# Attention start-up: per-head waits in the compressed-branch scores, next-group query projection interleaved between heads, and accumulator clears moved to fixed steps

A Trainium2 kernel in raw Bass, reviewed for correctness before it was run.

## The reference

~~~python
import jax, jax.numpy as jnp
from jax import lax
import numpy as np
D_MODEL = 1024
BATCH = 1
SEQ = 512
DEPTH = 2
N_A_LAYERS = DEPTH // 2
N_B_LAYERS = DEPTH - N_A_LAYERS
CONV_WIDTH = 3
N_HEADS = 16
HEAD_DIM = D_MODEL // N_HEADS
N_KV_HEADS = 4
GQA_GROUP = N_HEADS // N_KV_HEADS
CMP_BLOCK = 32
CMP_STRIDE = 16
CMP_HIDDEN = 4 * HEAD_DIM
SEL_BLOCK = 64
SEL_TOP = 16
WINDOW = 512
Q_BLOCK = 128
N_EXPERTS = 16
N_GROUPS = 4
EXPERTS_PER_GROUP = N_EXPERTS // N_GROUPS
TOP_K = 2
D_FF_EXPERT = D_MODEL // 2
ALPHA = (2 * DEPTH) ** 0.25
BETA = (8 * DEPTH) ** -0.25
LN_EPS = 1e-5
NEG = -1e30
FORCE = 1e9
kernel_name = "hybrid_shortconv_nsa_yoco_moe"
def layer_norm(x, g, b):
    xf = x.astype(jnp.float32)
    mu = jnp.mean(xf, -1, keepdims=True)
    var = jnp.mean(jnp.square(xf - mu), -1, keepdims=True)
    y = (xf - mu) * lax.rsqrt(var + LN_EPS)
    return (y * g.astype(jnp.float32) + b.astype(jnp.float32)).astype(x.dtype)
def masked_softmax(s, mask, axis):
    s = jnp.where(mask, s, NEG)
    m = jnp.max(s, axis=axis, keepdims=True)
    e = jnp.where(mask, jnp.exp(s - m), 0.0)
    return e / jnp.maximum(jnp.sum(e, axis=axis, keepdims=True), 1e-30)
def short_conv_mixer(u, w_in, conv_w, conv_b, w_out):
    bch = u @ w_in
    b_gate, c_gate, h = jnp.split(bch, 3, axis=-1)
    z = c_gate * h
    z = lax.conv_general_dilated(
        z, conv_w[:, None, :], window_strides=(1,),
        padding=[(CONV_WIDTH - 1, 0)],
        dimension_numbers=("NWC", "WIO", "NWC"),
        feature_group_count=D_MODEL) + conv_b
    return (b_gate * z) @ w_out
def nsa_shared_kv(s, w_kv, cmp_pe, cmp_w1, cmp_b1, cmp_w2, cmp_b2):
    B, S, _ = s.shape
    kv = (s @ w_kv).reshape(B, S, 6, N_KV_HEADS, HEAD_DIM)
    kv = jnp.transpose(kv, (2, 0, 3, 1, 4))
    k_c, v_c, k_s, v_s, k_w, v_w = kv[0], kv[1], kv[2], kv[3], kv[4], kv[5]
    n_cmp = (S - CMP_BLOCK) // CMP_STRIDE + 1
    idx = jnp.arange(n_cmp)[:, None] * CMP_STRIDE + jnp.arange(CMP_BLOCK)[None, :]
    def compress(t, i):
        blocks = t[:, :, idx] + cmp_pe[i]
        flat = blocks.reshape(B, N_KV_HEADS, n_cmp, CMP_BLOCK * HEAD_DIM)
        hdn = jax.nn.gelu(flat @ cmp_w1[i] + cmp_b1[i])
        return hdn @ cmp_w2[i] + cmp_b2[i]
    kc = compress(k_c, 0)
    vc = compress(v_c, 1)
    n_sel = S // SEL_BLOCK
    ks = k_s.reshape(B, N_KV_HEADS, n_sel, SEL_BLOCK, HEAD_DIM)
    vs = v_s.reshape(B, N_KV_HEADS, n_sel, SEL_BLOCK, HEAD_DIM)
    pad = ((0, 0), (0, 0), (WINDOW, 0), (0, 0))
    kw = jnp.pad(k_w, pad)
    vw = jnp.pad(v_w, pad)
    return kc, vc, ks, vs, kw, vw
def nsa_mixer(u, w_qg, b_g, w_o, kc, vc, ks, vs, kw, vw):
    B, S, _ = u.shape
    f32 = jnp.float32
    qg = u @ w_qg
    q = qg[..., :N_HEADS * HEAD_DIM].reshape(B, S, N_KV_HEADS, GQA_GROUP, HEAD_DIM)
    q = jnp.transpose(q, (0, 2, 3, 1, 4)) * (HEAD_DIM ** -0.5)
    g = jax.nn.sigmoid((qg[..., N_HEADS * HEAD_DIM:] + b_g).astype(f32))
    g = jnp.transpose(g.reshape(B, S, N_KV_HEADS, GQA_GROUP, 3), (0, 2, 3, 1, 4))
    n_cmp = kc.shape[2]
    n_sel = ks.shape[2]
    cmp_start = jnp.arange(n_cmp) * CMP_STRIDE
    cmp_end = cmp_start + CMP_BLOCK - 1
    sel_start = jnp.arange(n_sel) * SEL_BLOCK
    overlap = jnp.clip(
        jnp.minimum(cmp_start[:, None] + CMP_BLOCK, sel_start[None, :] + SEL_BLOCK)
        - jnp.maximum(cmp_start[:, None], sel_start[None, :]), 0, None).astype(f32) / CMP_BLOCK
    n_top = min(SEL_TOP, n_sel)
    bi = jnp.arange(B)[:, None, None, None]
    hi = jnp.arange(N_KV_HEADS)[None, :, None, None]
    jsel = jnp.arange(n_sel)
    def block(i):
        s0 = i * Q_BLOCK
        qb = lax.dynamic_slice_in_dim(q, s0, Q_BLOCK, axis=3)
        gb = lax.dynamic_slice_in_dim(g, s0, Q_BLOCK, axis=3)
        t = s0 + jnp.arange(Q_BLOCK)
        sc = jnp.einsum("bhgqd,bhnd->bhgqn", qb, kc).astype(f32)
        pc = masked_softmax(sc, cmp_end[None, :] <= t[:, None], -1)
        o_c = jnp.einsum("bhgqn,bhnd->bhgqd", pc.astype(vc.dtype), vc)
        imp = jnp.einsum("bhgqn,nj->bhqj", pc, overlap)
        cur = t // SEL_BLOCK
        allowed = jsel[None, :] <= cur[:, None]
        forced = (jsel[None, :] == 0) | (jsel[None, :] == cur[:, None]) | (jsel[None, :] == cur[:, None] - 1)
        score = jnp.where(forced & allowed, FORCE, jnp.where(allowed, imp, NEG))
        top_val, top_idx = lax.top_k(score, n_top)
        sel_ok = top_val > 0.5 * NEG
        kg = ks[bi, hi, top_idx]
        vg = vs[bi, hi, top_idx]
        kpos = top_idx[..., None] * SEL_BLOCK + jnp.arange(SEL_BLOCK)
        ms = sel_ok[..., None] & (kpos <= t[None, None, :, None, None])
        ssel = jnp.einsum("bhgqd,bhqnkd->bhgqnk", qb, kg).astype(f32)
        ps = masked_softmax(ssel, ms[:, :, None], (-2, -1))
        o_s = jnp.einsum("bhgqnk,bhqnkd->bhgqd", ps.astype(vg.dtype), vg)
        kwb = lax.dynamic_slice_in_dim(kw, s0, WINDOW + Q_BLOCK, axis=2)
        vwb = lax.dynamic_slice_in_dim(vw, s0, WINDOW + Q_BLOCK, axis=2)
        wpos = s0 - WINDOW + jnp.arange(WINDOW + Q_BLOCK)
        mw = (wpos[None, :] <= t[:, None]) & (wpos[None, :] > t[:, None] - WINDOW) & (wpos[None, :] >= 0)
        sw = jnp.einsum("bhgqd,bhkd->bhgqk", qb, kwb).astype(f32)
        pw = masked_softmax(sw, mw, -1)
        o_w = jnp.einsum("bhgqk,bhkd->bhgqd", pw.astype(vwb.dtype), vwb)
        o = gb[..., 0:1] * o_c + gb[..., 1:2] * o_s + gb[..., 2:3] * o_w
        return o.astype(u.dtype)
    o = lax.map(block, jnp.arange(S // Q_BLOCK))
    o = jnp.transpose(o, (1, 0, 4, 2, 3, 5)).reshape(B, S, N_HEADS * HEAD_DIM)
    return o @ w_o
def grouped_moe(u, router_w, router_bias, w_gu, w_down):
    B, S, D = u.shape
    f32 = jnp.float32
    tok = u.reshape(-1, D)
    aff = jax.nn.softmax((tok @ router_w).astype(f32), axis=-1)
    biased = aff + router_bias.astype(f32)
    grp_score = lax.top_k(biased.reshape(-1, N_GROUPS, EXPERTS_PER_GROUP), TOP_K)[0].sum(-1)
    best = jnp.argmax(grp_score, axis=-1)
    in_grp = (jnp.arange(N_EXPERTS) // EXPERTS_PER_GROUP)[None, :] == best[:, None]
    _, idx = lax.top_k(jnp.where(in_grp, biased, NEG), TOP_K)
    w = jnp.take_along_axis(aff, idx, axis=-1)
    w = w / jnp.sum(w, -1, keepdims=True)
    comb = jnp.sum(jax.nn.one_hot(idx, N_EXPERTS, dtype=f32) * w[..., None], axis=-2)
    out = jnp.zeros_like(tok)
    for e in range(N_EXPERTS):
        gate, up = jnp.split(tok @ w_gu[e], 2, axis=-1)
        out = out + comb[:, e:e + 1].astype(tok.dtype) * ((jax.nn.silu(gate) * up) @ w_down[e])
    return out.reshape(B, S, D)
def setup_inputs(seed: int = 0) -> dict:
    key = jax.random.key(seed)
    ks = jax.random.split(key, 24)
    f32 = jnp.float32
    D = D_MODEL
    nrm = lambda k, shape, s: jax.random.normal(k, shape, f32) * s
    gate_pattern = jnp.repeat(jnp.array([0.0, 0.0, 1.0, 0.0, 0.0, 1.0], f32), D)
    return {
        "x": nrm(ks[0], (BATCH, SEQ, D), 1.0),
        "c": nrm(ks[1], (BATCH, D), 1.0),
        "ada_w": nrm(ks[2], (DEPTH, D, 6 * D), 0.1 * D ** -0.5),
        "ada_b": gate_pattern[None, :] + nrm(ks[3], (DEPTH, 6 * D), 0.02),
        "ln_g": 1.0 + nrm(ks[4], (DEPTH, 2, D), 0.02),
        "ln_b": nrm(ks[5], (DEPTH, 2, D), 0.02),
        "conv_w_in": nrm(ks[6], (N_A_LAYERS, D, 3 * D), D ** -0.5),
        "conv_w": nrm(ks[7], (N_A_LAYERS, CONV_WIDTH, D), CONV_WIDTH ** -0.5),
        "conv_b": nrm(ks[8], (N_A_LAYERS, D), 0.02),
        "conv_w_out": nrm(ks[9], (N_A_LAYERS, D, D), BETA * D ** -0.5),
        "w_kv": nrm(ks[10], (D, 6 * N_KV_HEADS * HEAD_DIM), D ** -0.5),
        "cmp_pe": nrm(ks[11], (2, CMP_BLOCK, HEAD_DIM), 0.02),
        "cmp_w1": nrm(ks[12], (2, CMP_BLOCK * HEAD_DIM, CMP_HIDDEN), (CMP_BLOCK * HEAD_DIM) ** -0.5),
        "cmp_b1": nrm(ks[13], (2, CMP_HIDDEN), 0.02),
        "cmp_w2": nrm(ks[14], (2, CMP_HIDDEN, HEAD_DIM), CMP_HIDDEN ** -0.5),
        "cmp_b2": nrm(ks[15], (2, HEAD_DIM), 0.02),
        "w_qg": nrm(ks[16], (N_B_LAYERS, D, N_HEADS * HEAD_DIM + 3 * N_HEADS), D ** -0.5),
        "b_g": nrm(ks[17], (N_B_LAYERS, 3 * N_HEADS), 0.02),
        "w_o": nrm(ks[18], (N_B_LAYERS, N_HEADS * HEAD_DIM, D), BETA * (N_HEADS * HEAD_DIM) ** -0.5),
        "router_w": nrm(ks[19], (D, N_EXPERTS), D ** -0.5),
        "router_bias": nrm(ks[20], (N_EXPERTS,), 0.01),
        "w_gu": nrm(ks[21], (DEPTH, N_EXPERTS, D, 2 * D_FF_EXPERT), D ** -0.5),
        "w_down": nrm(ks[22], (DEPTH, N_EXPERTS, D_FF_EXPERT, D), BETA * D_FF_EXPERT ** -0.5),
    }
def reference(x, c, ada_w, ada_b, ln_g, ln_b, conv_w_in, conv_w, conv_b, conv_w_out,
              w_kv, cmp_pe, cmp_w1, cmp_b1, cmp_w2, cmp_b2, w_qg, b_g, w_o,
              router_w, router_bias, w_gu, w_down):
    mod = jnp.einsum("bd,lde->lbe", jax.nn.silu(c), ada_w) + ada_b[:, None, :]
    shared = None
    for l in range(DEPTH):
        sh1, sc1, g1, sh2, sc2, g2 = jnp.split(mod[l][:, None, :], 6, axis=-1)
        u = x * (1.0 + sc1) + sh1
        if l < N_A_LAYERS:
            y = short_conv_mixer(u, conv_w_in[l], conv_w[l], conv_b[l], conv_w_out[l])
        else:
            if l == N_A_LAYERS:
                shared = nsa_shared_kv(x, w_kv, cmp_pe, cmp_w1, cmp_b1, cmp_w2, cmp_b2)
            lb = l - N_A_LAYERS
            y = nsa_mixer(u, w_qg[lb], b_g[lb], w_o[lb], *shared)
        x = layer_norm(ALPHA * x + g1 * y, ln_g[l, 0], ln_b[l, 0])
        u = x * (1.0 + sc2) + sh2
        y = grouped_moe(u, router_w, router_bias, w_gu[l], w_down[l])
        x = layer_norm(ALPHA * x + g2 * y, ln_g[l, 1], ln_b[l, 1])
    return x
_drawn_inputs = setup_inputs
def setup_inputs(seed=0):
    import zlib
    import numpy as np
    out = dict(_drawn_inputs(seed))
    spreads = {}
    factors = {'cmp_pe': 13.681, 'cmp_b1': 5.288, 'cmp_b2': 4.704, 'b_g': 26.675}
    for name, (base, spread) in spreads.items():
        noise = np.random.default_rng([zlib.crc32(name.encode()), seed]).standard_normal(out[name].shape)
        drawn = base * np.exp(spread * noise) if base else spread * noise
        out[name] = __import__('jax').numpy.asarray(drawn.astype(out[name].dtype))
    for name, factor in factors.items():
        out[name] = (out[name] * factor).astype(out[name].dtype)
    return out
~~~

## The kernel before

This version passed the check below.

Parts that the change does not touch are left out, as marked.

~~~python
from contextlib import ExitStack
import concourse.bass as bass
from concourse import mybir
F32 = mybir.dt.float32
F32R = mybir.dt.float32r
BF16 = mybir.dt.bfloat16
U32 = mybir.dt.uint32
ALU = mybir.AluOpType
ACT = mybir.ActivationFunctionType
AX_X = mybir.AxisListType.X
P = 128
BANK = 512
D = 1024
SEQ = 512
DEPTH = 2
KD = D // P
TT = SEQ // P
NH, HD, NKV = 16, 64, 4
GQA = NH // NKV
NCMP, CMP_STRIDE, CMP_BLOCK = 31, 16, 32
NE, NG, EPG, FF = 16, 4, 4, 512
ALPHA = (2 * DEPTH) ** 0.25
LN_EPS = 1e-5
NEG = -1e30
LEAST = 2.0 ** -125
BLK = 2048
NRAW = 6
NSPLIT = 3
NADA = 4
CAP = 128
LIMIT = CAP
EBLK = 6
SH1, SC1, G1, SH2, SC2, G2 = range(6)
C_CW, C_CB, C_B1, C_B2, C_PE, C_PES, C_AB = 0, 24, 32, 36, 45, 77, 109
def hybrid_trunk(nc, x, c, ada_w, ada_b, ln_g, ln_b, conv_w_in, conv_w, conv_b, conv_w_out,
# ... lines 36 to 43 left out
    cmp1 = [cmp_w1[i].rearrange("(k p) n -> p k n", p=P)[:, 8 * kh:8 * kh + 8, :]
            for i in range(2) for kh in range(2)]
    qw = [w_qg[0].rearrange("(k p) n -> p k n", p=P)[:, :, g * 2 * P:(g + 1) * 2 * P] for g in range(NKV)]
    ow = [cols4(w_o[0], kh, n * BANK) for n in range(2) for kh in range(2)]
    B_CONV = 0
    B_COUT = B_CONV + len(conv_in)
    B_MOE = [B_COUT + len(conv_out), 0]
    B_KV = B_MOE[0] + NE * EBLK
    B_KVG = [B_KV, B_KV + 2, B_KV + 6]
    B_CMP = [B_KV + 4, B_KV + 8]
    B_Q = B_KV + len(kv) + len(cmp1)
    B_O = B_Q + len(qw)
    B_MOE[1] = B_O + len(ow)
    B_END = B_MOE[1] + NE * EBLK
    def shape_block(ap, src):
        return ap.rearrange("p (k n) -> p k n", n=src.shape[2])
    with ExitStack() as ctx:
# ... lines 61 to 72 left out
        def sem(name):
            return ctx.enter_context(nc.semaphore(name))
# ... lines 75 to 88 left out
        KB = 1024
# ... lines 90 to 138 left out
        bank = [ctx.enter_context(nc.psum_tensor(f"bank{i}", [P, BANK], F32)) for i in range(3)]
        turned2 = ctx.enter_context(nc.psum_tensor("bank34", [P, 2 * BANK], F32))
        bank += [turned2[:, r * BANK:(r + 1) * BANK] for r in range(2)]
        bank += [ctx.enter_context(nc.psum_tensor("bank5", [P, BANK], F32))]
        turned4 = ctx.enter_context(nc.psum_tensor("bank67", [P, 2 * BANK], F32))
# ... lines 144 to 163 left out
        ROW_SLOT = {("mod", SC1): 1, ("mod", SH1): 2, ("g", 0): 1, ("b", 0): 2, ("mod", G1): 0,
                    ("mod", G2): 0}
        mod_order = [(l, v) for l in range(DEPTH) for v in (SC1, SH1, G1, SC2, SH2, G2)]
        R = {k: i for i, k in enumerate(row_plan)}
# ... lines 168 to 216 left out
        N_SMALL = 9
# ... lines 218 to 238 left out
        N_CONST = 6
        FOLD_MADE = 4
        class AdaPass:
            def __init__(self, j0, j1, ring, accs, bias, row_, n_ring, n_acc):
                self.j0, self.j1, self.ring, self.accs, self.bias, self.row = j0, j1, ring, accs, bias, row_
                self.n_ring, self.n_acc = n_ring, n_acc
                n = j1 - j0
                self.loaded = [Count(f"ada{j0}_in{i}", 16 * n * KD // n_ring) for i in range(n_ring)]
                self.cleared = Count("ada_cleared", n if bias is None else 1)
                self.bias_in, self.mac = Count(f"ada{j0}_bias_in", 16 * n), Count("ada_mac", n * KD)
                self.summed, self.row_made, self.stored = (Count("mod_sum", n), Count("mod_row", 2 * n),
                                                           Count("mod_stored", 16 * n))
# ... lines 251 to 255 left out
        PRO_BANK = ((3, 2), (7, 7))
# ... lines 257 to 331 left out
        ada_a = AdaPass(2, 8, ada, acc, bias0, modrow, NADA, 2)
        ada_b2 = AdaPass(8, 12, ada2, acc2, None, acc2, NADA, 4)
        def ada_loads(pool, s, j):
            l, v = mod_order[j]
            n = j - s.j0
            if s.bias is None:
                pool.wait_ge(*s.cleared.at(n + 1))
# ... lines 339 to 349 left out
        def mod_store(pool, s, j):
            pool.wait_ge(*s.row_made.at(2 * (j - s.j0 + 1)))
            row_ap = s.row[0:1, (j - s.j0) % s.n_acc, :] if s.bias is None else s.row[0:1, :]
            pool.dma_start(scratch["mods"][j:j + 1, :], row_ap).then_inc(s.stored.sem, 16)
        def mod_stored(pool, j):
            s = ada_a if j < ada_a.j1 else ada_b2
            pool.wait_ge(*s.stored.at(16 * (j - s.j0 + 1 if j < ada_a.j1 else 4)))
        def row_load(pool, key):
            kind, l, v = key
            if kind == "mod":
                j = mod_order.index((l, v))
                mod_stored(pool, j)
                src = scratch["mods"][j, :]
            else:
                src = (ln_g if kind == "g" else ln_b)[l, v]
            if row_count(key):
                pool.wait_ge(row_used[row_slot(key)], row_count(key))
            pool.dma_start(row(key), src.partition_broadcast(P)).then_inc(row_in[row_slot(key)], 16)
        def ada_clear(dve, s, n):
            if n >= s.n_acc:
                dve.wait_ge(*s.stored.at(16 * (n - s.n_acc + 1)))
            nc.vector.memset(s.accs[:, n % s.n_acc, :], 0.0).then_inc(s.cleared.sem, 1)
        def ada_macs(dve, s, t0, n):
            for t in range(t0, min(t0 + n, (s.j1 - s.j0) * KD)):
                j, k = t // KD, t % KD
                dve.wait_ge(*s.loaded[t % s.n_ring].at(16 * (t // s.n_ring + 1)))
                if k == 0 and s.bias is None and j + 1 < s.j1 - s.j0:
                    ada_clear(dve, s, j + 1)
                if k == 0:
                    dve.wait_ge(*s.bias_in.at(16 * (j + 1)))
                    if s.bias is not None and j >= s.n_acc:
                        dve.wait_ge(*s.summed.at(j - s.n_acc + 1))
                    if s.bias is not None and j == 0:
                        dve.wait_ge(*pro_cols.at(4))
                if t:
                    dve.wait_ge(*s.mac.at(t))
                a = s.accs[:, j % s.n_acc, :]
                nc.vector.scalar_tensor_tensor(out=a, in0=s.ring[:, t % s.n_ring, :], scalar=silu_c[:, k:k + 1],
                                               in1=a if k or s.bias is None else s.bias[:], op0=ALU.mult,
                                               op1=ALU.add).then_inc(s.mac.sem, 1)
        def mac_half_dve(dve, s, t, h):
            j, k = t // KD, t % KD
            if h == 0:
                dve.wait_ge(*s.loaded[t % s.n_ring].at(16 * (t // s.n_ring + 1)))
                if k == 0:
                    if j + 1 < s.j1 - s.j0:
                        ada_clear(dve, s, j + 1)
                    dve.wait_ge(*s.bias_in.at(16 * (j + 1)))
                if t:
                    dve.wait_ge(*s.mac.at(t))
            c_ = slice(h * BANK, (h + 1) * BANK)
            a = s.accs[:, j % s.n_acc, c_]
            m = nc.vector.scalar_tensor_tensor(out=a, in0=s.ring[:, t % s.n_ring, c_], scalar=silu_c[:, k:k + 1], in1=a,
                                               op0=ALU.mult, op1=ALU.add)
            if h == 1:
                m.then_inc(s.mac.sem, 1)
        def mod_sums(pe, s, j, banks):
            n = j - s.j0
            pe.wait_ge(*s.mac.at((n + 1) * KD))
            if n >= 1:
                pe.wait_ge(*s.row_made.at(2 * n))
            for h in range(2):
                m = nc.tensor.matmul(banks[h][0:1, :], ones_col[:, 0:1],
                                     s.accs[:, n % s.n_acc, h * BANK:(h + 1) * BANK], start=True, stop=True)
            m.then_inc(s.summed.sem, 1)
        def mod_rows(act, s, j, banks):
            n = j - s.j0
            act.wait_ge(*s.summed.at(n + 1))
            if n >= 1:
                act.wait_ge(*s.stored.at(16 * n))
            dst = s.row[0:1, n % s.n_acc, :] if s.bias is None else s.row[0:1, :]
            for h in range(2):
                nc.scalar.activation(dst[:, h * BANK:(h + 1) * BANK], banks[h][0:1, :],
                                     ACT.Copy).then_inc(s.row_made.sem, 1)
        class Turn:
            def __init__(self, ready=None, banks=(4, 5, 6, 7), split=True):
                self.banks = banks
                self.ready = ready or Count("turn_ready", TT)
                self.turned = Count("turn_turned", 2 * TT)
                self.hi, self.lo = Count("turn_hi", 2 * TT), Count("turn_lo", 2 * TT * split)
        def turn_pe_rows(pe, s, src, i):
            pe.wait_ge(*s.ready.at(i + 1))
            if i >= 2:
                pe.wait_ge(*s.lo.at(2 * i - 2))
            for k in range(KD):
                for r in range(2):
# ... lines 436 to 632 left out
        N_CIN = len(conv_in)
        MACS = (0, 0, 6, 4, 4, 4, 6, 6, 6, 4, 2, 2)
        MACS_LAST = (5, 9)
        SUM_AT = {5: 2, 7: 3, 8: 4, 10: 5}
        def conv_bank(g, m):
            return bank[4 + m if g == 1 else m]
        def conv_product(eng, g, m):
            if m < 3:
                eng.wait_ge(conv_mm, 3 * g + m + 1)
            else:
                eng.wait_ge(blk_used, conv_order.index((g, 1)) + 1)
        def conv_pe(pe):
            for b in range(N_CIN):
# ... lines 646 to 824 left out
        def front_rows_pool(pool, s):
# ... lines 826 to 828 left out
            row_load(pool, ("b", l, 0))
            mod_stored(pool, mod_order.index((l, SC2)))
            pool.dma_start(us[:, 1, :], scratch["mods"][mod_order.index((l, SC2)), :].partition_broadcast(P)
                           ).then_inc(s.pre_in.sem, 16)
        def front_pool(pool, s):
            l = s.l
            mod_stored(pool, mod_order.index((l, SH2)))
            pool.dma_start(brow[:], scratch["mods"][mod_order.index((l, SH2)), :].partition_broadcast(P)
                           ).then_inc(s.pre_in.sem, 16)
            for i, src in enumerate((scratch["mods"][mod_order.index((l, SC2)), :],
                                     scratch["mods"][mod_order.index((l, SH2)), :], ln_g[l, 0], ln_b[l, 0],
                                     ln_g[l, 1], ln_b[l, 1])):
                pool.dma_start(mod_r[KD * i:KD * (i + 1), :], src.rearrange("(k p) -> k p", p=P)).then_inc(s.pre_in.sem, 16)
# ... lines 842 to 850 left out
        POOL_ROWS = 2
# ... lines 852 to 870 left out
        PAIRS = NE // 2
# ... lines 872 to 921 left out
        IN_HALVES = ("xg_turned", "sg_made", "h_made", "h_turned", "ht_hi_made", "ht_lo_made")
# ... lines 923 to 998 left out
        def route_dve(dve, s):
            def go(ins):
                link(dve, dve_n, dve_step, ins)
            V = nc.vector
# ... lines 1003 to 1034 left out
        def picks_dve(dve, s):
            def go(ins):
                link(dve, dve_n, dve_step, ins)
            V = nc.vector
# ... lines 1039 to 1043 left out
        def counts_dve(dve, s):
            def go(ins):
                link(dve, dve_n, dve_step, ins)
            V = nc.vector
# ... lines 1048 to 1074 left out
        def pass_dve(dve, s):
            def go(ins):
                link(dve, dve_n, dve_step, ins)
            V = nc.vector
# ... lines 1079 to 1084 left out
        def far_dve(dve, s):
            def go(ins):
                link(dve, dve_n, dve_step, ins)
            V = nc.vector
# ... lines 1089 to 1242 left out
        HALF = FF // 2
# ... lines 1244 to 1446 left out
        OVER_STEPS = 6 + 2 * TT
# ... lines 1448 to 1513 left out
        def over_dve(dve, s):
# ... lines 1515 to 1517 left out
            V = nc.vector
# ... lines 1519 to 1666 left out
        END_BANKS = ((0, 1), (2, 3), (6, 7), (4, 5))
# ... lines 1668 to 1745 left out
        SEL, WIN = 0, 1
        HC = 2
        NC4 = NKV * NCMP
        VW = HD
        vsw = at("vsw", [P, 2, TT, NKV, VW], F32, S0)
        S1 = S0 + (2 * TT * NKV * VW * 4 + 31) // 32 * 32
        NF = NC4 + 1
        fl_lo = at("fl_lo", [P, 16, NF], F32R, S1 + 8 * KB)
# ... lines 1754 to 1756 left out
        craw = at("craw", [P, HC * P], F32, S1 + 7 * KB)
        q2 = at("q2", [P, 2, GQA, SEQ], F32R, S1)
        vo0 = at("vo0", [P, 2, SEQ], F32R, S1 + 16 * KB)
        prob = at("prob", [P, 3, SEQ], F32, S1 + 20 * KB)
        prob_t = at("prob_t", [P, 3, SEQ], F32, S1 + 26 * KB)
        k2 = at("k2", [P, NKV, 4, SEQ], F32R, V0)
        vo = at("vo", [P, NKV, 4, SEQ], F32R, V0)
        w2 = at("w2", [P, 2, HC, HD], F32, S1)
        h1 = at("h1", [P, 2, HC, NC4], F32, S1 + KB)
# ... lines 1766 to 1771 left out
        def anew(name, shape, dt=F32):
# ... lines 1773 to 1777 left out
            return at(name, shape, dt, here)
        kc2_hi = anew("kc2_hi", [P, NKV, 32], F32R)
        kc2_lo = anew("kc2_lo", [P, NKV, 32], F32R)
        causal = anew("causal", [P, SEQ], BF16)
        causal_c = anew("causal_c", [P, TT, 32], BF16)
        gates = anew("gates", [P, TT, NH, 3])
        bg = at("bg", [P, 3 * NH], F32, C0)
        has_c = at("has_c", [P, 1], F32, C0 + 192)
        vc = anew("vc", [P, NKV, HD])
        snm = at("snm", [P, 4, 2], F32, C0 + 224)
        cmax = at("cmax", [P, TT, GQA], F32, C0 + 256)
        asum = at("asum", [P, 4, 2], F32, C0 + 320)
        rsum = at("rsum", [P, 4, 2], F32, C0 + 352)
        assert aat[0] <= A0 + 4 * KB
        vcz = at("vcz", [P, NKV, GQA, HD], F32, A0 + 4 * KB)
        prob_c = at("prob_c", [P, TT, GQA, 32], F32, A0 + 8 * KB)
        prob_ct = at("prob_ct", [P, SEQ], F32, A0 + 10 * KB)
        vb2 = at("vb2", [P, HD], F32, S1 + 3 * KB + 512)
# ... lines 1796 to 1803 left out
        gate_copied, gate_turned = sem("gate_copied"), sem("gate_turned")
        q_mm, q_hi, q_lo = sem("q_mm"), sem("q_hi"), sem("q_lo")
        x_saved = sem("x_saved")
        def kv_first_pe(pe):
# ... lines 1808 to 1889 left out
        def k_copies(sp, g):
            sp.wait_ge(kv_klo, 2 * g)
            for part in range(2):
                for h in range(2):
                    for o in range(2):
                        sp.dma_start(k2[o * HD:(o + 1) * HD, h:NKV:2, 2 * part + g - 1, :].bitcast(F32),
                                     kst[h * HD:(h + 1) * HD, 2 * part:2 * part + 2, :].bitcast(F32)).then_inc(k_in.sem, 16)
        def v_dve(dve, g):
# ... lines 1898 to 1905 left out
        FL_OPS = 17
        FL_PARTS = [(h, half, q) for h in range(NKV) for half in range(2) for q in range(2)]
# ... lines 1908 to 1969 left out
        def compress_out_pe(pe, i):
# ... lines 1971 to 1978 left out
            else:
                for h in range(NKV):
                    for hc in range(HC):
                        mm = nc.tensor.matmul(bank[3][0:NCMP, h * HD:(h + 1) * HD],
# ... lines 1983 to 2007 left out
        def vc_dve(dve):
            dve.wait_ge(kc_mm, 2)
            nc.vector.tensor_tensor(vc[0:NCMP, :, :], bank[3][0:NCMP, 0:NKV * HD].rearrange("p (h d) -> p h d", d=HD),
                                    bc(vb2[0:NCMP, :], [NCMP, NKV, HD], 1), ALU.add).then_inc(kc_made, 1)
        SCALE = HD ** -0.5
        def gate_pe(pe):
# ... lines 2014 to 2019 left out
        def q_pe(pe):
            pe.wait_ge(kv_klo, 4)
            for c_ in range(2):
# ... lines 2023 to 2029 left out
                for k in range(KD):
                    q_part_pe(pe, 0, c_, k)
        def q_bank(g, c_):
            return bank[7] if g else bank[c_]
        def q_part_pe(pe, g, c_, k):
            b = B_Q + g
            if k == 0:
# ... lines 2037 to 2039 left out
                elif g:
                    pe.wait_ge(q_lo, 4 * g + 2 * c_)
                if g >= 2 and c_ == 0:
                    pe.wait_ge(*ada_b2.row_made.at(2 * (g - 1)))
            cols = slice(2 * k * P + c_ * P, 2 * k * P + (c_ + 1) * P)
            m = mm3(q_bank(g, c_)[:], w_hi[:, b % NSPLIT, cols], w_lo[:, b % NRAW, cols], u_hi[:, k, :], u_lo[:, k, :],
# ... lines 2046 to 2057 left out
        def q_heads_dve(dve, g, c_):
            for h in range(2):
                dve.wait_ge(q_hi, 4 * g + 2 * c_ + h + 1)
                part, other = slice(h * HD, (h + 1) * HD), slice((1 - h) * HD, (2 - h) * HD)
                nc.vector.scalar_tensor_tensor(out=q2[other, g % 2, 2 * c_ + h, :], in0=q_bank(g, c_)[part, :],
                                               scalar=SCALE, in1=q2[part, g % 2, 2 * c_ + h, :].bitcast(F32),
                                               op0=ALU.mult, op1=ALU.subtract).then_inc(q_lo, 1)
        def wg_act(act):
            act.wait_ge(wg_in, 16)
# ... lines 2067 to 2079 left out
        def q_dve(dve):
            dve.wait_ge(gate_turned, 1)
            dve.wait_ge(att_in, 16 * 3)
            nc.vector.tensor_tensor(gates[:].rearrange("p i h j -> p i (h j)"),
                                    bank[7][:, 0:TT * 48].rearrange("p (i n) -> p i n", n=48),
                                    bc(bg[:], [P, TT, 48], 1), ALU.add).then_inc(gate_sum, 1)
            dve.wait_ge(x_saved, 16 * TT)
            dve.wait_ge(*turn_q.turned.at(2 * TT))
            ada_clear(dve, ada_b2, 0)
            dve.wait_ge(gate_sig, 1)
            dve.wait_ge(att_const, 8)
            nc.vector.tensor_scalar(gates[:, 0, :, 0:1], gates[:, 0, :, 0:1], has_c[:, 0:1], None, ALU.mult
                                    ).then_inc(gate_made, 1)
            q_heads_dve(dve, 0, 0)
            q_heads_dve(dve, 0, 1)
        NUG = 1 + 5 * GQA
        NU = NKV * NUG
        NSG = 1 + 5 * GQA // 2
        NS = NKV * NSG
        PIECES = (((SEL, 3, 0),), ((WIN, 3, 0),), ((SEL, 1, 0), (WIN, 1, 2 * P)),
                  ((SEL, 0, 0), (SEL, 2, P)), ((WIN, 0, 0), (WIN, 2, P)))
        (att_s, att_nm, att_exp, att_rec, att_sc, att_t, att_tc, att_v, att_oh, att_olo, half_sum) = (
            sem("att_" + n) for n in ("s", "nm", "exp", "rec", "sc", "t", "tc", "v", "oh", "olo", "half"))
        attc_sub, vcz_made = sem("attc_sub"), sem("vcz_made")
        def unit(u):
            g, j = divmod(u, NUG)
            step = (j - 1) // 2
            return g, step // 5 * 2 + (j - 1) % 2, step % 5, u - g - 1
        def is_cmp(u):
            return u % NUG == 0
        def units_of(s):
            g, j = divmod(s, NSG)
            return [NUG * g] if j == 0 else [NUG * g + 2 * j - 1, NUG * g + 2 * j]
        def scores_pe(pe, u):
            g, hh_, kind, n = unit(u)
            o = bank[u % 3]
            if u >= 3:
                pe.wait_ge(att_exp, u - 2)
            if is_cmp(u):
                pe.wait_ge(q_lo, 4 * (g + 1))
                nc.tensor.matmul(o[:], identb[:], causal_c[:].unsqueeze(2).to_broadcast([P, TT, GQA, 32]), start=True,
                                 stop=False, skip_group_check=True)
                for i in range(TT):
                    for h in range(GQA):
                        o_ = o[:, (i * GQA + h) * 32:(i * GQA + h + 1) * 32]
                        q = q2[:, g % 2, h, i * P:(i + 1) * P]
                        nc.tensor.matmul(o_, q, kc2_hi[:, g, :], start=False, stop=False, skip_group_check=True)
                        m = nc.tensor.matmul(o_, q, kc2_lo[:, g, :], start=False, stop=(i == TT - 1 and h == GQA - 1),
                                             skip_group_check=True)
            else:
                for br, i, c0 in PIECES[kind]:
                    w = (i + 1) * P
                    q = q2[:, g % 2, hh_, i * P:(i + 1) * P]
                    nc.tensor.matmul(o[:, c0:c0 + w], q, k2[:, g, br, 0:w], start=True, stop=False)
                    m = nc.tensor.matmul(o[:, c0:c0 + w], q, k2[:, g, 2 + br, 0:w], start=False, stop=True)
            m.then_inc(att_s, 1)
        def turn_pe_unit(pe, u):
            g, hh_, kind, n = unit(u)
            if is_cmp(u) or hh_ % 2 == 0:
                after(pe, att_tc, u)
            pe.wait_ge(att_sc, u + 1)
            for k in range(TT):
                if is_cmp(u):
                    m = nc.tensor.transpose(bank[3][:, k * P:(k + 1) * P],
                                            prob_c[:, k, :, :].rearrange("p h n -> p (h n)"), ident[:])
                    continue
                for r in range(2):
                    rows_ = slice(r * HD, (r + 1) * HD)
                    c0 = (hh_ % 2 * TT + k) * HD
                    m = nc.tensor.transpose(bank[3 + r][:, c0:c0 + HD], prob[rows_, n % 3, k * P:(k + 1) * P],
                                            ident[rows_, rows_])
            m.then_inc(att_t, 1)
        def values_pe(pe, us_):
            g, hh_, kind, n = unit(us_[0])
            pair = 2 * g + hh_ // 2
            o = bank[5 + pair % 2]
            pe.wait_ge(att_tc, us_[1] + 1)
            if kind == 0:
                if pair >= 2:
                    pe.wait_ge(att_olo, pair - 1)
                for x in range(2):
                    nc.tensor.matmul(o[x * HD:(x + 1) * HD, :], vcz[:, g, hh_ + x, :], prob_ct[:], start=True, stop=False,
                                     skip_group_check=True)
            for q, (br, i, c0) in enumerate(PIECES[kind]):
                for k in range(i + 1):
                    for x in range(2):
                        m = nc.tensor.matmul(o[x * HD:(x + 1) * HD, i * P:(i + 1) * P], vsw[:, br, k, g, :],
                                             prob_t[:, (n + x) % 3, c0 + k * P:c0 + (k + 1) * P], start=False,
                                             stop=(kind == 4 and q == 1 and k == i), skip_group_check=True)
            m.then_inc(att_v, 1)
        def v_chunk(k, part):
            return vo0[:, part, :] if k == 0 else vo[:, (k - 1) // 2, (k - 1) % 2 * 2 + part, :]
        def o_hi_act(act, pair):
            act.wait_ge(att_v, 5 * pair + 5)
            nc.scalar.activation(v_chunk(pair, 0), bank[5 + pair % 2][:], ACT.Copy).then_inc(att_oh, 1)
        def o_lo_dve(dve, pair):
            dve.wait_ge(att_oh, pair + 1)
            nc.vector.tensor_tensor(v_chunk(pair, 1), bank[5 + pair % 2][:], v_chunk(pair, 0).bitcast(F32), ALU.subtract
                                    ).then_inc(att_olo, 1)
        def pair_ended(s):
            if 0 <= s < NS and s % NSG in (5, 10):
                return [2 * (s // NSG) + s % NSG // 10]
            return []
        MOD_STEPS = (NSG - 1, 2 * NSG - 1, 3 * NSG - 1, 3 * NSG + 1)
        TAIL_STEP = 3 * NSG + 2
        O_STEPS = (36, 38, 40)
        EARLY_TILE = 40
        def mod_sum_pe(pe, n):
            pe.wait_ge(*ada_b2.mac.at((n + 1) * KD))
            pe.wait_ge(q_lo, min(4 * (n + 2), NH))
            if n:
                pe.wait_ge(*ada_b2.row_made.at(2 * n))
            for h in range(2):
                m = nc.tensor.matmul(bank[7][32 * h:32 * h + 1, :], ones_col[:, 0:1],
                                     acc2[:, n, h * BANK:(h + 1) * BANK], start=True, stop=True, skip_group_check=True)
            m.then_inc(half_sum, 1)
        def mod_sum_act(act, n):
            act.wait_ge(half_sum, n + 1)
            for h in range(2):
                nc.scalar.activation(acc2[0:1, n, h * BANK:(h + 1) * BANK], bank[7][32 * h:32 * h + 1, :], ACT.Copy
                                     ).then_inc(ada_b2.row_made.sem, 1)
            mod_store(act, ada_b2, 8 + n)
        wo = Proj("wo", B_O, (0, 1, 2, 7, 3, 4, 5, 6))
        def out_tile_pe(pe, n, kh, i):
            b = B_O + 2 * n + kh
            if i == 0:
                pe.wait_ge(lo_done, b + 1)
            if n == 0 and kh == 0:
                if i == 3:
                    pe.wait_ge(lo_done, b + 1)
                    pe.wait_ge(*ada_b2.row_made.at(8))
                else:
                    pe.wait_ge(att_exp, NU)
            if n == 1 and kh == 0 and i == 0:
                pe.wait_ge(att_tc, NU)
                cols_pe(pe, moes[1])
            if n == 1 and kh == 0 and i == TT - 1:
                pe.wait_ge(*moes[1].pre.at(1))
            o = bank[wo.banks[4 * n + i]]
            wh = w_hi[:, b % NSPLIT, :].rearrange("p (k n) -> p k n", k=4)
            wl = w_lo[:, b % NRAW, :].rearrange("p (k n) -> p k n", k=4)
            t = slice(i * P, (i + 1) * P)
            for kk in range(4):
                k = 4 * kh + kk
                if n == 0 and i == (0 if kh else 3):
                    pe.wait_ge(att_olo, k + 1)
                m = mm3(o[:], v_chunk(k, 0)[:, t], v_chunk(k, 1)[:, t], wh[:, kk, :], wl[:, kk, :],
                        start=(k == 0), stop=(k == KD - 1))
            if i == (TT - 1 if n or kh else TT - 2):
                m.then_inc(blk_used, 1)
            elif kh == 1:
                m.then_inc(wo.mm.sem, 1)
        def attention_pe(pe):
            pe.wait_ge(att_const, 8)
            pe.wait_ge(kv_v, 8)
            pe.wait_ge(*k_in.at(16 * 16))
            pe.wait_ge(vcz_made, 1 + GQA)
            for s in range(NS):
                g, j = divmod(s, NSG)
                q_parts = [2 * (j % 5) + k for k in range(2)] if g + 1 < NKV and j % 5 != 4 and j < 9 else []
                for u in units_of(s):
                    scores_pe(pe, u)
                if s >= TAIL_STEP:
                    for u in units_of(s - 1):
                        turn_pe_unit(pe, u)
                if s >= 2 and (s - 2) % NSG:
                    values_pe(pe, units_of(s - 2))
                if 1 <= s < TAIL_STEP:
                    for u in units_of(s - 1):
                        turn_pe_unit(pe, u)
                for k in q_parts:
                    q_part_pe(pe, g + 1, j // 5, k)
                if s in MOD_STEPS:
                    mod_sum_pe(pe, MOD_STEPS.index(s))
                if s == EARLY_TILE:
                    out_tile_pe(pe, 0, 0, 3)
            out_tile_pe(pe, 0, 0, 0)
            for u in units_of(NS - 1):
                turn_pe_unit(pe, u)
            values_pe(pe, units_of(NS - 2))
            out_tile_pe(pe, 0, 0, 1)
            values_pe(pe, units_of(NS - 1))
            out_tile_pe(pe, 0, 0, 2)
            for n, kh in ((0, 1), (1, 0), (1, 1)):
                for i in range(TT):
                    out_tile_pe(pe, n, kh, i)
        def exp_act(act, u):
            g, hh_, kind, n = unit(u)
            if is_cmp(u):
                act.wait_ge(attc_sub, g + 1)
                nc.scalar.activation(prob_c[:], prob_c[:], ACT.Exp).then_inc(att_exp, 1)
                return
            act.wait_ge(att_nm, u - g)
            if n >= 3:
                act.wait_ge(att_t, n - 3 + 1 + (n - 3) // (NUG - 1) + 1)
            for q, (br, i, c0) in enumerate(PIECES[kind]):
                w = (i + 1) * P
                m = nc.scalar.activation(prob[:, n % 3, c0:c0 + w], bank[u % 3][:, c0:c0 + w], ACT.Exp,
                                         bias=snm[:, u % 4, q:q + 1], scale=-1.0, accum_out=asum[:, u % 4, q:q + 1])
            m.then_inc(att_exp, 1)
        def probs_act(act, u):
            g, hh_, kind, n = unit(u)
            act.wait_ge(att_t, u + 1 if is_cmp(u) else u + 2 - hh_ % 2)
            if is_cmp(u):
                if g >= 1:
                    act.wait_ge(att_v, 5 * (2 * g - 1) + 1)
                dst, src = prob_ct[:], bank[3]
            else:
                if n >= 3:
                    act.wait_ge(att_v, (n - 3) // 2 + 1)
                dst = prob_t[:, n % 3, :].rearrange("p (k r q) -> p k r q", k=TT, r=2)
                src = turned2[:].rearrange("p (r x k q) -> p x k r q", r=2, x=2, k=TT)[:, hh_ % 2, :, :, :]
            nc.scalar.activation(dst, src, ACT.Copy).then_inc(att_tc, 1)
        def attention_act(act):
            for s in range(NS + 3):
                g, j = divmod(s, NSG)
                if g + 1 < NKV and j in (4, 9):
                    q_heads_act(act, g + 1, j // 5)
                if s < NS:
# ... lines 2299 to 2305 left out
                if s in MOD_STEPS:
                    mod_sum_act(act, MOD_STEPS.index(s))
                if s in O_STEPS:
                    split_hi(act, B_O + O_STEPS.index(s))
        def max_dve(dve, u):
            g, hh_, kind, n = unit(u)
            dve.wait_ge(att_s, u + 1)
            o = bank[u % 3]
            if is_cmp(u):
                s_ = o[:].rearrange("p (i h n) -> p i h n", h=GQA, n=32)
                if g >= 1:
                    dve.wait_ge(att_t, u - NUG + 1)
                link(dve, dve_n, dve_step, nc.vector.tensor_reduce(cmax[:], s_, AX_X, ALU.max))
                nc.vector.tensor_tensor(prob_c[:], s_, bc(cmax[:], [P, TT, GQA, 32], 3), ALU.subtract
                                        ).then_inc(attc_sub, 1)
                return
            for q, (br, i, c0) in enumerate(PIECES[kind]):
                w = (i + 1) * P
                m = nc.vector.tensor_tensor_reduce(out=o[:, c0:c0 + w], in0=o[:, c0:c0 + w], in1=causal[:, SEQ - w:],
                                                   scale=-1.0, scalar=-NEG, op0=ALU.add, op1=ALU.min,
                                                   accum_out=snm[:, u % 4, q:q + 1])
            m.then_inc(att_nm, 1)
        def recip_dve(dve, u):
            g, hh_, kind, n = unit(u)
            dve.wait_ge(att_exp, u + 1)
            if is_cmp(u):
                link(dve, dve_n, dve_step, nc.vector.tensor_reduce(cmax[:], prob_c[:], AX_X, ALU.add))
                link(dve, dve_n, dve_step, nc.vector.reciprocal(cmax[:], cmax[:]))
                nc.vector.tensor_tensor(cmax[:], cmax[:], gates[:, :, GQA * g:GQA * (g + 1), 0], ALU.mult
                                        ).then_inc(att_rec, 1)
            else:
                q = len(PIECES[kind])
                nc.vector.reciprocal(rsum[:, u % 4, 0:q], asum[:, u % 4, 0:q]).then_inc(att_rec, 1)
        def attention_dve(dve):
            dve.wait_ge(gate_made, 1)
            for s in range(NS + 3):
                g, j = divmod(s, NSG)
                if s < NS:
                    for u in units_of(s):
                        max_dve(dve, u)
                    for h, u in enumerate(units_of(s)):
                        if s < 4 * KD:
                            mac_half_dve(dve, ada_b2, s, h)
                        recip_dve(dve, u)
                    if s < 4 * KD and j == 0:
                        mac_half_dve(dve, ada_b2, s, 1)
                if g + 1 < NKV and j in (4, 9):
                    q_heads_dve(dve, g + 1, j // 5)
                if s == 1:
                    split_lo(dve, B_Q + 3)
                if s - 1 in O_STEPS:
                    split_lo(dve, B_O + O_STEPS.index(s - 1))
                for pair in pair_ended(s - 2):
                    o_lo_dve(dve, pair)
        def scale_pool(pool, u):
            g, hh_, kind, n = unit(u)
            pool.wait_ge(att_rec, u + 1)
            if is_cmp(u):
                m = nc.gpsimd.tensor_tensor(prob_c[:], prob_c[:], bc(cmax[:], [P, TT, GQA, 32], 3), ALU.mult)
            else:
                for q, (br, i, c0) in enumerate(PIECES[kind]):
                    part = prob[:, n % 3, c0:c0 + (i + 1) * P]
                    gate = gates[:, i, GQA * g + hh_, 1 + br:2 + br]
                    m = nc.gpsimd.tensor_scalar(part, part, rsum[:, u % 4, q:q + 1], gate, ALU.mult, ALU.mult)
            m.then_inc(att_sc, 1)
        def attention_pool(pool):
            pool.wait_ge(*turn_q.ready.at(TT))
            nc.gpsimd.memset(vcz[:], 0.0).then_inc(vcz_made, 1)
            pool.wait_ge(vcz_made, 1)
            pool.wait_ge(kc_made, 3)
            for r in range(GQA):
                nc.gpsimd.tensor_copy(vcz[32 * r:32 * r + NCMP, :, r, :], vc[0:NCMP, :, :]).then_inc(vcz_made, 1)
            for u in range(NU):
                scale_pool(pool, u)
        def att_pe(pe):
            kv_pe(pe, 0)
            kv_pe(pe, 1)
            compress_pe(pe, 0, 0)
            compress_pe(pe, 0, 1)
            kv_pe(pe, 2)
            pe.wait_ge(fl_lo_made, 2 * FL_OPS)
            turn_pe_rows(pe, turn_q, xt[:, 0, :], 0)
            pe.wait_ge(kv_v, 6)
            turn_pe_rows(pe, turn_q, xt[:, 1, :], 1)
            compress_pe(pe, 1, 0)
            turn_pe_rows(pe, turn_q, xt[:, 2, :], 2)
# ... lines 2392 to 2488 left out
        def att_sp(sp):
# ... lines 2490 to 2505 left out
            for j in range(8, 12):
                ada_loads(sp, ada_b2, j)
            sp.wait_ge(*ada_b2.mac.at(4 * KD))
            for b in range(4):
                load_block(sp, B_O + b, ow[b])
            sp.wait_ge(*ada_b2.stored.at(16 * 4))
            for i in range(TT):
                sp.dma_start(xt[:, i, :], scratch["x"][i * P:(i + 1) * P, :]).then_inc(x_back, 16)
# ... lines 2514 to 2629 left out
_INS = ['x', 'c', 'ada_w', 'ada_b', 'ln_g', 'ln_b', 'conv_w_in', 'conv_w', 'conv_b', 'conv_w_out', 'w_kv', 'cmp_pe',
        'cmp_w1', 'cmp_b1', 'cmp_w2', 'cmp_b2', 'w_qg', 'b_g', 'w_o', 'router_w', 'router_bias', 'w_gu', 'w_down']
def kernel(**inputs):
# ... lines 2633 to 2637 left out
    for name in _INS:
        a = _np.ascontiguousarray(inputs[name])
        arrays[f"in_{name}_dram"] = a
        args.append(nc.dram_tensor(f"in_{name}_dram", a.shape, F32, kind="ExternalInput").ap())
    out = nc.dram_tensor("out_0_dram", (1, SEQ, D), F32, kind="ExternalOutput").ap()
    scratch = {name: nc.dram_tensor(f"scratch_{name}", shape, F32, kind="Internal").ap() for name, shape in
# ... lines 2644 to 2649 left out
~~~

## The change

The change shortens the PE stall at the start of each key/value group. The compressed-branch scores now go head by head, each head waiting only for its own query rows, and three slices of the next group's query projection run on PE between the heads. The remaining slices are respread over later steps by a table. On DVE, the clears of the modulation accumulators leave the first step of each row and move to steps 1, 9 and 17.

~~~diff
--- before.py
+++ after.py
@@ -391,10 +391,8 @@
             j, k = t // KD, t % KD
             if h == 0:
                 dve.wait_ge(*s.loaded[t % s.n_ring].at(16 * (t // s.n_ring + 1)))
                 if k == 0:
-                    if j + 1 < s.j1 - s.j0:
-                        ada_clear(dve, s, j + 1)
                     dve.wait_ge(*s.bias_in.at(16 * (j + 1)))
                 if t:
                     dve.wait_ge(*s.mac.at(t))
             c_ = slice(h * BANK, (h + 1) * BANK)
@@ -2115,18 +2113,20 @@
             o = bank[u % 3]
             if u >= 3:
                 pe.wait_ge(att_exp, u - 2)
             if is_cmp(u):
-                pe.wait_ge(q_lo, 4 * (g + 1))
                 nc.tensor.matmul(o[:], identb[:], causal_c[:].unsqueeze(2).to_broadcast([P, TT, GQA, 32]), start=True,
                                  stop=False, skip_group_check=True)
-                for i in range(TT):
-                    for h in range(GQA):
+                for h in range(GQA):
+                    pe.wait_ge(q_lo, 4 * g + h + 1)
+                    for i in range(TT):
                         o_ = o[:, (i * GQA + h) * 32:(i * GQA + h + 1) * 32]
                         q = q2[:, g % 2, h, i * P:(i + 1) * P]
                         nc.tensor.matmul(o_, q, kc2_hi[:, g, :], start=False, stop=False, skip_group_check=True)
                         m = nc.tensor.matmul(o_, q, kc2_lo[:, g, :], start=False, stop=(i == TT - 1 and h == GQA - 1),
                                              skip_group_check=True)
+                    if g + 1 < NKV and h < GQA - 1:
+                        q_part_pe(pe, g + 1, 0, h)
             else:
                 for br, i, c0 in PIECES[kind]:
                     w = (i + 1) * P
                     q = q2[:, g % 2, hh_, i * P:(i + 1) * P]
@@ -2179,8 +2179,9 @@
         def pair_ended(s):
             if 0 <= s < NS and s % NSG in (5, 10):
                 return [2 * (s // NSG) + s % NSG // 10]
             return []
+        CLEAR_STEPS = (1, KD + 1, 2 * KD + 1)
         MOD_STEPS = (NSG - 1, 2 * NSG - 1, 3 * NSG - 1, 3 * NSG + 1)
         TAIL_STEP = 3 * NSG + 2
         O_STEPS = (36, 38, 40)
         EARLY_TILE = 40
@@ -2228,28 +2229,33 @@
             if i == (TT - 1 if n or kh else TT - 2):
                 m.then_inc(blk_used, 1)
             elif kh == 1:
                 m.then_inc(wo.mm.sem, 1)
+        Q_PARTS = {1: (3, 4, 5), 2: (6,), 3: (7,), 5: (0, 1), 6: (2, 3), 7: (4, 5), 8: (6, 7)}
         def attention_pe(pe):
             pe.wait_ge(att_const, 8)
             pe.wait_ge(kv_v, 8)
             pe.wait_ge(*k_in.at(16 * 16))
             pe.wait_ge(vcz_made, 1 + GQA)
             for s in range(NS):
                 g, j = divmod(s, NSG)
-                q_parts = [2 * (j % 5) + k for k in range(2)] if g + 1 < NKV and j % 5 != 4 and j < 9 else []
+                q_parts = Q_PARTS.get(j, ()) if g + 1 < NKV else ()
                 for u in units_of(s):
                     scores_pe(pe, u)
                 if s >= TAIL_STEP:
                     for u in units_of(s - 1):
                         turn_pe_unit(pe, u)
                 if s >= 2 and (s - 2) % NSG:
                     values_pe(pe, units_of(s - 2))
+                if j == 1:
+                    for k in q_parts:
+                        q_part_pe(pe, g + 1, 0, k)
                 if 1 <= s < TAIL_STEP:
                     for u in units_of(s - 1):
                         turn_pe_unit(pe, u)
-                for k in q_parts:
-                    q_part_pe(pe, g + 1, j // 5, k)
+                if j > 1:
+                    for k in q_parts:
+                        q_part_pe(pe, g + 1, j // 5, k)
                 if s in MOD_STEPS:
                     mod_sum_pe(pe, MOD_STEPS.index(s))
                 if s == EARLY_TILE:
                     out_tile_pe(pe, 0, 0, 3)
@@ -2348,8 +2354,10 @@
                             mac_half_dve(dve, ada_b2, s, h)
                         recip_dve(dve, u)
                     if s < 4 * KD and j == 0:
                         mac_half_dve(dve, ada_b2, s, 1)
+                    if s in CLEAR_STEPS:
+                        ada_clear(dve, ada_b2, 1 + CLEAR_STEPS.index(s))
                 if g + 1 < NKV and j in (4, 9):
                     q_heads_dve(dve, g + 1, j // 5)
                 if s == 1:
                     split_lo(dve, B_Q + 3)
~~~

## The check

The check is the build for the chip, then a run in the instruction-level simulator with its race detector on. The run must end, and the outputs must be finite and agree with the reference within bounds. The ways it can end:

A. it passes
B. a data race: two accesses to the same memory (SBUF, PSUM or DRAM) that nothing orders, a PSUM bank conflict among them
C. a semaphore race: a wait that different increments can meet, or an increment or clear that is not ordered with a wait and can change what the wait sees
D. deadlock or hang: instructions wait on each other for ever, whether the build finds the cycle, the simulator stops, or the run times out
E. NaN or inf turns up in an output or on the way
F. wrong values: finite, but they differ from the reference by more than the check allows
G. a read of memory that was never written or still holds another tile's data, or an access out of bounds
H. the build refuses the kernel: no space, an operand or instruction that the hardware rules do not allow, or a check of the builder such as low-precision accumulation
I. the chip stops the program with an error

## The review, before the run

**Accumulator clears.** Row 0 is still cleared in `q_dve`. `CLEAR_STEPS` is (1, 9, 17) and clears rows 1, 2 and 3. Their first accumulations are at t = 8, 16 and 24, and each still waits on `bias_in`. The visible part of `ada_loads` waits for `cleared.at(n + 1)` first. That makes four increments for four waits, each clear lands seven steps early, and no cycle forms. All clears follow the `x_saved` and `turn_q.turned` waits. Safe.

**Slice coverage.** For c_=0, k = 0, 1, 2 run inside the scores, then 3, 4, 5 at j=1, 6 at j=2 and 7 at j=3. For c_=1, pairs run at j = 5 to 8. Each k appears once and in order. The product still ends at j=3 and j=8, before the head splits at j=4 and j=9. Safe.

**Accumulation and `m`.** The last matmul is still i=3, h=3, so `stop` and `m.then_inc(att_s, 1)` sit on the right instruction. No slice follows head 3. The slices accumulate in bank 7 and the scores in bank `u % 3`, so neither `start` clears the other's bits.

**Bank 7 reuse.** For g ≥ 1, the preceding `mod_sum_pe` at steps 10, 21 and 32 has already waited for `q_lo` of 8, 12 and 16. Group g's heads have therefore left bank 7. For g = 0, the gate sum reads bank 7 earlier in `q_dve` than the first `q_lo` increment. Safe.

**Possible deadlock.** `q_part_pe(2, 0, 0)` now waits for `row_made` 2 before PE issues step 11's `values_pe` and transposes. ACT makes that row at step 10. This is fine if `probs_act` trails by a step, as PE's transposes of `units_of(s - 1)` suggest. The exact ACT lines are not shown.

**Least trusted: bank 0 at u = 0.** `q_bank` returns `bank[7] if g else bank[c_]`. Group 0's heads 0 and 1 therefore sit in bank 0, and heads 2 and 3 in bank 1. The first compressed unit has u = 0, so `o = bank[u % 3]` is also bank 0.

The old `pe.wait_ge(q_lo, 4 * (g + 1))` stood before the mask matmul. It did two jobs: q2 was ready, and bank 0 had been drained. The new code issues the mask matmul over all of `o[:]` with `start=True` before any `q_lo` wait. `if u >= 3` skips the `att_exp` wait here.

The readers are `q_heads_dve(dve, 0, 0)`, which takes `in0=q_bank(g, c_)[part, :]`, and the ACT split feeding `q_hi`. Nothing visible orders those reads before the mask write. The waits opening `attention_pe` cover constants, V, the K copies and `vcz_made`. The last goes back to `kc_made`, which does not depend on the query splits.

Even after `q_lo` reaches 1, head 0's score matmuls write all 128 partitions of bank 0. DVE may still be reading head 1 from partitions 64:128. Only `q_lo` ≥ 2 would free the bank, and it is awaited after head 0's writes.

On the chip this is TensorE writing a bank and quadrant that another engine reads. The Trainium skill's PSUM page says the hardware does not arbitrate this; it raises a collision error. A detector that follows semaphores should report it whatever the timing. Later groups are safe: their u is at least 21, so `att_exp` guards the bank, and their queries use bank 7.

The remaining escape is a hidden `q_lo` wait in `q_pe` or between it and `attention_pe`. Group 0's two products use separate banks, so there was no earlier reason for one.

Chances: A 13%, B 78%, C 1%, D 4%, E 0.5%, F 2%, G 0.5%, H 0.5%, I 0.5%.

Forecast: B

## The result

The version failed with a data race.

~~~text
PsumBankConflict: PSUM bank conflict (core 0): PE WRITE(bank0) and the earlier Activation READ(bank0) both use PSUM bank 0, partitions 0-31, and nothing orders them: the earlier instruction is Activation instruction #445 and engine PE is only synchronized with Activation instructions through #443. Two engines may not access one 2048-byte PSUM bank within the same 32-partition quadrant at the same time, reads included and whether or not their bytes overlap (here partitions 0-63 on Activation and 0-127 on PE): the bank is one single-ported RAM per partition and the hardware does not arbitrate. On trn2 the NEFF runs to completion and NRT reports TRAINIUM_NC_ERROR_TYPE_PSUM_COLLISION (NRT_EXEC_COMPLETED_WITH_ERR, code 1004), a colliding read can return corrupted data and a colliding Activation or DVE write is mostly dropped; measured for every pairing of a PE write, an Activation read or write and a DVE read or write in one block, clean across quadrants and across banks. Order the two with a semaphore wait, or put them on different banks. (neuron-cc's scheduler fences such pairs, in a pass concourse does not run; Tile serializes the accesses to each PSUM bank.)
Prior Instruction I-2295 : ACT Activation wait:S[q_mm]>=1 out=[dt.float32r@q2_158_set:[[4096, 64], [1, 512]]] in=[dt.float32@bank0_set:[[512, 64], [1, 512]], 0, 0.125, 0] func=ActivationFunctionType.Copy  update:S[q_hi]++1
Current Instruction I-8757 :  PE Matmult wait:S[vcz_made]>=5 out=[dt.float32@bank0_set:[[512, 128], [1, 512]]] in=[dt.bfloat16@causal_c_174_set:[[128, 128], [32, 4], [0, 4], [1, 32]], dt.bfloat16@identb_54_set:[[128, 128], [1, 128]]] start_tensor_calc=True stop_tensor_calc=False tile_size=(128, 128) tile_position=(0, 0) 
~~~

## The repair

A later version passed the same check. Against the failing version:

~~~diff
--- before.py
+++ after.py
@@ -2108,22 +2108,24 @@
         def units_of(s):
             g, j = divmod(s, NSG)
             return [NUG * g] if j == 0 else [NUG * g + 2 * j - 1, NUG * g + 2 * j]
         def scores_pe(pe, u):
             g, hh_, kind, n = unit(u)
             o = bank[u % 3]
             if u >= 3:
                 pe.wait_ge(att_exp, u - 2)
             if is_cmp(u):
+                pe.wait_ge(q_lo, 4 * g + 2)
                 nc.tensor.matmul(o[:], identb[:], causal_c[:].unsqueeze(2).to_broadcast([P, TT, GQA, 32]), start=True,
                                  stop=False, skip_group_check=True)
                 for h in range(GQA):
-                    pe.wait_ge(q_lo, 4 * g + h + 1)
+                    if h >= 2:
+                        pe.wait_ge(q_lo, 4 * g + h + 1)
                     for i in range(TT):
                         o_ = o[:, (i * GQA + h) * 32:(i * GQA + h + 1) * 32]
                         q = q2[:, g % 2, h, i * P:(i + 1) * P]
                         nc.tensor.matmul(o_, q, kc2_hi[:, g, :], start=False, stop=False, skip_group_check=True)
                         m = nc.tensor.matmul(o_, q, kc2_lo[:, g, :], start=False, stop=(i == TT - 1 and h == GQA - 1),
                                              skip_group_check=True)
                     if g + 1 < NKV and h < GQA - 1:
                         q_part_pe(pe, g + 1, 0, h)
             else:
~~~

## Which parts matter

Each of these was run through the same check:

- only the part of the repair at lines 2117 to 2117 (from `nc.tensor.matmul(o[:], identb[:], causal_c[:].unsqueeze(2).to_broadcas`) of the failing version: passed the check
- only the part of the repair at lines 2120 to 2120 (from `pe.wait_ge(q_lo, 4 * g + h + 1)`) of the failing version: failed with a data race, as before

## Why

The fault is the removal of one wait that did two jobs. In the version that passed, `scores_pe` ran `pe.wait_ge(q_lo, 4 * (g + 1))` before the mask matmul of a compressed unit. That wait showed that q2 was complete. For group 0 it also showed that the query product had been read out of the PSUM bank which the mask matmul overwrites.

The bank numbers are as follows. `q_bank` returns `bank[7] if g else bank[c_]`, so group 0's first product (heads 0 and 1) lies in bank 0 and its second (heads 2 and 3) in bank 1. The first compressed unit has u = 0, and `o = bank[u % 3]` is bank 0. The guard `if u >= 3` gives no `att_exp` wait there.

The changed code issues the mask matmul on all of `o[:]` with `start=True` first, and only then reaches `pe.wait_ge(q_lo, 4 * g + h + 1)`. The last wait in front of the matmul is `pe.wait_ge(vcz_made, 1 + GQA)`, which is 5. The message shows exactly that: the Matmult carries `wait:S[vcz_made]>=5` and writes bank 0 on 128 partitions from `causal_c` and `identb`.

The other party is an ACT Copy with scale 0.125, which is `HD ** -0.5`. It waits on `q_mm` 1, reads 64 partitions of bank 0 into q2 and increments `q_hi`. Partitions 0-63 and the first `q_mm` count fit head 0 of group 0's first product. PE was synchronized with Activation only through #443, and this read is #445, so no semaphore path reached it.

The message names only this first pair. By the code, three more reads were open: ACT's read for head 1, and the two in `q_heads_dve(dve, 0, 0)`, which takes `in0=q_bank(g, c_)[part, :]`.

The line that cures it is `pe.wait_ge(q_lo, 4 * g + 2)` before the mask matmul, and that part alone passed. For g = 0 it waits for `q_lo` 2, which DVE reaches only after both of its reads of bank 0. Each of those first waits on `q_hi`, so both ACT reads are also done. All four readers are ordered before the write, so the hazard is gone and not merely hidden.

One increment would not be enough. The mask matmul writes partitions 0-127, while head 1 is read from 64-127 (a wait for 1 there: not run).

The second part, `if h >= 2:` around the per-head wait, failed alone with the same race. With the first part in place it only skips waits for 4g+1 and 4g+2, which are already met. Heads 2 and 3 still wait one by one. Bank 1 is first overwritten by unit 1, which comes after `q_lo` 4.

For later groups, u is 21, 42 or 63, the `att_exp` wait applies, and the queries are in bank 7. The early wait can cost some overlap in group 0; how much was not measured.

`CLEAR_STEPS`, `Q_PARTS` and the `q_part_pe` calls between heads are unchanged in the repaired version, so none of them had to change for the check to pass. The evidence does not settle how close in time the two accesses were, or whether any output value was wrong.

## On a chip

Yes, harm is possible if the two accesses overlap: the Trainium skill's PSUM page states that the chip does not arbitrate a TensorE write against a ScalarE or VectorE read in one bank and quadrant, raises a collision error and can return wrong data to the reader. By the code, a mask matmul that ran before the split would also overwrite the query product. No hardware run shows whether the timing would bring either about.

## The review in hindsight

The forecast was right, and so was the cause. The deciding step was to ask what else the removed wait protected: "It did two jobs: q2 was ready, and bank 0 had been drained." Putting u = 0 into `bank[u % 3]` and group 0 into `q_bank` showed that both name bank 0, and `if u >= 3` showed that no other guard applied.

The review also worked out that only `q_lo` ≥ 2 frees the bank, which is the value that the repair waits for.

One sentence was firmer than the visible code allowed: that `kc_made` "does not depend on the query splits". Some of the lines behind it are left out. The review did keep open a hidden wait in `q_pe` or before `attention_pe`, and the tool's report that PE knew ACT only through #443 closed that question.

## What to carry to other kernels

When a wait is moved or split more finely, list every hazard it covered: the data it announces and also the buffers whose readers it shows to be finished. Check the first trip separately, because guards such as `if u >= 3` are absent there and the bank may still hold the output of an earlier stage. A matmul that writes all 128 partitions needs every earlier reader of that bank finished, on every engine, not only the reader of the slice it will use next.
